# A change to a kernel

A Trainium2 kernel in Tile. Each change is traced through the code before it is run; then its result is given, and at the end why.

## The inputs

From the reference program:

~~~python
D_MODEL = 1024
BATCH = 1
SEQ = 1024
DEPTH = 1
GDN_HEADS = 4
GDN_HEAD_DIM = 128
GDN_WIDTH = GDN_HEADS * GDN_HEAD_DIM
GDN_CONV = 4
GDN_CHUNK = 64
DIL_HEADS = 8
DIL_HEAD_DIM = 64
DIL_WIDTH = DIL_HEADS * DIL_HEAD_DIM
DIL_PATTERNS = ((128, 1), (512, 4), (2048, 16))
BAND_BLOCK = 128
MIX_WIDTH = GDN_WIDTH + DIL_WIDTH
IN_COLS = 3 * GDN_WIDTH + GDN_WIDTH + 2 * GDN_HEADS + 3 * DIL_WIDTH
D_FF = 2816
FFN_CONV = 3
EPS = 1e-6
kernel_name = "hymba_gdn_dilated_convffn"
_drawn_inputs = setup_inputs
def setup_inputs(seed: int = 0) -> dict:
    key = jax.random.key(seed)
    ks = jax.random.split(key, 14)
    f32 = jnp.float32
    x = jax.random.normal(ks[0], (BATCH, SEQ, D_MODEL), f32)
    norm1_w = 1.0 + 0.02 * jax.random.normal(ks[1], (DEPTH, D_MODEL), f32)
    w_in = jax.random.normal(ks[2], (DEPTH, D_MODEL, IN_COLS), f32) * D_MODEL ** -0.5
    conv_qkv_w = jax.random.normal(ks[3], (DEPTH, GDN_CONV, 3 * GDN_WIDTH), f32) * GDN_CONV ** -0.5
    a_log = jnp.log(jax.random.uniform(ks[4], (DEPTH, GDN_HEADS), f32, 1.0, 16.0))
    dt = jnp.exp(jax.random.uniform(ks[5], (DEPTH, GDN_HEADS), f32, math.log(1e-3), math.log(1e-1)))
    dt_bias = dt + jnp.log(-jnp.expm1(-dt))
    gdn_norm_w = 1.0 + 0.02 * jax.random.normal(ks[6], (DEPTH, GDN_HEAD_DIM), f32)
    w_out = jax.random.normal(ks[7], (DEPTH, MIX_WIDTH, D_MODEL), f32) * MIX_WIDTH ** -0.5
    norm2_w = 1.0 + 0.02 * jax.random.normal(ks[8], (DEPTH, D_MODEL), f32)
    w_up = jax.random.normal(ks[9], (DEPTH, D_MODEL, 2 * D_FF), f32) * D_MODEL ** -0.5
    ffn_conv_w = jax.random.normal(ks[10], (DEPTH, FFN_CONV, 2 * D_FF), f32) * FFN_CONV ** -0.5
    w_down = jax.random.normal(ks[11], (DEPTH, D_FF, D_MODEL), f32) * D_FF ** -0.5
    final_norm_w = 1.0 + 0.02 * jax.random.normal(ks[12], (D_MODEL,), f32)
    return {"x": x, "norm1_w": norm1_w, "w_in": w_in, "conv_qkv_w": conv_qkv_w,
            "a_log": a_log, "dt_bias": dt_bias, "gdn_norm_w": gdn_norm_w, "w_out": w_out,
            "norm2_w": norm2_w, "w_up": w_up, "ffn_conv_w": ffn_conv_w, "w_down": w_down,
            "final_norm_w": final_norm_w}
def setup_inputs(seed=0):
    import zlib
    import numpy as np
    out = dict(_drawn_inputs(seed))
    spreads = {}
    factors = {'norm1_w': 3.633, 'gdn_norm_w': 6.476, 'norm2_w': 12.03, 'final_norm_w': 8.342}
    for name, (base, spread) in spreads.items():
        noise = np.random.default_rng([zlib.crc32(name.encode()), seed]).standard_normal(out[name].shape)
        drawn = base * np.exp(spread * noise) if base else spread * noise
        out[name] = __import__('jax').numpy.asarray(drawn.astype(out[name].dtype))
    for name, factor in factors.items():
        out[name] = (out[name] * factor).astype(out[name].dtype)
    return out
~~~

## The kernel

This version passes the check below. Parts that the changes do not touch are left out, as marked.

~~~python
import numpy as np
from contextlib import ExitStack
import concourse.bass as bass
import concourse.tile as tile
from concourse import mybir
F32 = mybir.dt.float32
F32R = mybir.dt.float32r
AF = mybir.ActivationFunctionType
OP = mybir.AluOpType
AX = mybir.AxisListType
PSUM = bass.MemoryType.PSUM
DRAM = bass.MemoryType.DRAM
P = 128
S = 1024
KT = 8
H = 4
NCH = 8
FT = 22
NEG = -1.0e30
APART = 0.5
KSLACK = 1.0
EPS = 1e-6
SLOTS = {"kT": 2, "kU": 2, "dv": 2, "dw": 2, "kt": 4, "uy": 5, "qa": 4, "ev": 2, "go": 2, "Xa": 7, "Xb": 9}
TURNS = {"kT*": ("kT", "kU"), "dv*": ("dv", "dw"), "X": ("Xa",) * 7 + ("Xb",) * 9}
HTAGS = ("kU", "kU", "dw", "dw", "kt", "kt", "kt", "kt", "uy", "uy", "uy", "uy", "uy", "qa", "qa", "qa", "qa",
# ... lines 26 to 28 left out
PTAGS = ("Xb",) * 9 + ("Xa",) * 2
TOKEN = "pe"
SLACK = 3.0
HOP = 0.5
ASLACK = 1.2
MSLACK = 1.5
PSLACK = 0.5
TSLACK = -1.0, -1.1
SSLACK = -1.0
URGENT = 400
VISITS = ((("a0",),), (("a1", "b0"),), (("a2", "b1"), ("c0",)), (("a3", "b2"), ("c1", "d0")),
          (("b3",), ("c2", "d1")), (("c3", "d2"),), (("d3",),))
VISITS = [[[(s[0], int(s[1])) for s in run] for run in visit] for visit in VISITS]
DENSE = ([("k", 3), ("V", 0), ("V", 1)] + [(c, h) for h in range(4) for c in "qv"]
         + [("a", p, i) for p in range(4) for i in range(2)] + [("z", h) for h in range(4)])
class Weave:
    def __init__(self):
        self.pe = 0.0
        self.free = {}
        self.ready = {}
        self.made = {}
        self.used = {}
        self.rings = {}
        self.streams = []
        self.done = set()
    def add(self, level, gen):
        self.streams.append([self.pe, level, len(self.streams), gen])
    def slot(self, tile, tag, bufs):
        ring = self.rings.setdefault(tag, [])
        name = tile.tensor.name
        self.ready[name] = self.used.get(ring[-bufs], 0.0) if len(ring) >= bufs else 0.0
        ring.append(name)
        return tile
    def slot_free(self, tag, bufs):
        ring = self.rings.get(tag, [])
        return self.used.get(ring[-bufs], 0.0) - self.pe if len(ring) >= bufs else 0.0
    def account(self, engine, us, outs, ins, lag):
        names = [a.tensor.name for a in outs + ins]
        free = max(self.free.get(engine, 0.0), self.pe)
        t = max([free] + [d.get(n, 0.0) for n in names for d in (self.ready, self.made)]) + us
        self.free[engine] = free + us
        for n in names:
            self.used[n] = max(self.used.get(n, 0.0), t + lag)
        for a in outs:
            self.ready[a.tensor.name] = t + lag
    def product(self, us, out, *ins):
        names = [a.tensor.name for a in ins] + [out.tensor.name]
        self.pe = max([self.pe] + [self.ready.get(n, 0.0) for n in names]) + us
        for n in names:
            self.used[n] = max(self.used.get(n, 0.0), self.pe + 0.25)
        self.made[out.tensor.name] = self.pe + 0.25
    def need(self, *tiles, slack=0.0):
        return max([0.0] + [self.ready.get(t.tensor.name, 0.0) for t in tiles]) - self.pe + slack
    def until(self, name):
        while name not in self.done:
            yield 0.3
    def run(self):
        idle = 0
        while self.streams:
            ready = [s for s in self.streams if s[0] <= self.pe]
            if not ready:
                self.pe = min(s[0] for s in self.streams)
                idle += 1
# ... lines 92 to 101 left out
class Engine:
    def __init__(self, wv, eng, name, fixed, per, lag=0.28, first=None):
        self.args = wv, eng, name, fixed, per, lag, first
    def __getattr__(self, op):
        wv, eng, name, fixed, per, lag, first = self.args
        def call(*a, **kw):
            aps = [x for x in a + tuple(kw.values()) if hasattr(x, "tensor")]
            acc = [kw["accum_out"]] if "accum_out" in kw else []
            n = float(np.prod(aps[0].shape[1:]))
            us = 0.3 + 0.165 * n if kw.get("op") == OP.pow else fixed + per * n
            if "func" not in kw and acc and name == "scalar" and a[2] == AF.Square:
                us += 0.15
            wv.account(name, us, aps[:1] + acc, aps[1:], lag)
            if first is None:
                return getattr(eng, op)(*a, **kw)
            with first(offset=URGENT):
                return getattr(eng, op)(*a, **kw)
        return call
def hybrid_layer(tc, I, out):
    nc = tc.nc
    wv = Weave()
# ... lines 123 to 131 left out
    cp = es.enter_context(tc.tile_pool(name="cp", bufs=1))
    wp = es.enter_context(tc.tile_pool(name="wp", bufs=1))
    lp = es.enter_context(tc.tile_pool(name="lp", bufs=1))
    sp = es.enter_context(tc.tile_pool(name="sp", bufs=1))
    pp_ = es.enter_context(tc.tile_pool(name="pp", bufs=2, space=PSUM))
    dp = es.enter_context(tc.tile_pool(name="dp", bufs=1, space=DRAM))
    def tile_(pool, shape, dt, name, tag, bufs):
        return wv.slot(pool.tile(list(shape), dt, name=name, tag=tag, bufs=bufs), tag, bufs)
    turns = {}
    def A(name, tag, dt=F32, shape=(P, 1024)):
        if tag in TURNS:
            i = turns[tag] = turns.get(tag, -1) + 1
            tag = TURNS[tag][i % len(TURNS[tag])]
        return tile_(lp, shape, dt, name, tag, SLOTS[tag])
    def X(name, dt=F32R):
        return A(name, "X", dt)
    def const(name, shape, src=None):
        t = cp.tile(list(shape), F32, name=name)
        if src is not None:
            sy.dma_start(t, src)
        return t
    order = mybir.DependencyInfo(mybir.DependencyClass.NoSync, mybir.DependencyReason.DATA)
    def after(inst, anchor, reason="keeps a slot free until it is needed"):
        tc.add_manual_dep(inst.ins, anchor.ins.name, order, reason=reason)
    def mm(dst, lhs, rhs, us, start=True, stop=True, **kw):
        tc.stamp_issue_order_token(nc.tensor.matmul(dst, lhs, rhs, start=start, stop=stop, **kw).ins, TOKEN)
        wv.product(us, dst, lhs, rhs)
    def tp(dst, src, idt=None, us=0.11):
        tc.stamp_issue_order_token(nc.tensor.transpose(dst, src, ident if idt is None else idt).ins, TOKEN)
        wv.product(us, dst, src)
    def mm3(dst, lhs, rhs, first, last, **kw):
        us = 0.2135 * rhs[0].shape[-1] / 512
        mm(dst, lhs[0], rhs[0], us, first, False, **kw)
        mm(dst, lhs[0], rhs[1], us, False, False, **kw)
        mm(dst, lhs[1], rhs[0], us, False, last, **kw)
    last = {}
    def split(src, hi, lo):
        last["whi"] = ac.activation(hi, src, AF.Copy)
        return ve.tensor_tensor(lo, src, hi.bitcast(F32), op=OP.subtract)
    def raw_weight(src, n=1024):
        st = tile_(wp, [P, n], F32, "wst", "wst", 2)
        sy.dma_start(st, src)
        return st
    def weight(src, n=1024, st=None, spare=False):
        if st is None:
            st = raw_weight(src, n)
        hi = tile_(wp, [P, n], F32R, "whi", "whi", 2)
        lo = tile_(wp, [P, n], F32R, "wlo", "wlo", 2)
        if spare:
            ac.activation(hi, st, AF.Copy)
            po_.tensor_tensor(lo, st, hi.bitcast(F32), op=OP.subtract)
        else:
            split(st, hi, lo)
        return hi, lo
    def wk_by_halves(src):
        st = raw_weight(src)
        hi = tile_(wp, [P, 1024], F32R, "whi", "whi", 2)
        lo = tile_(wp, [P, 1024], F32R, "wlo", "wlo", 2)
        for h in range(2):
            sl = half(h)
            ua.activation(hi[:, sl], st[:, sl], AF.Copy)
            uv.tensor_tensor(lo[:, sl], st[:, sl], hi[:, sl].bitcast(F32), op=OP.subtract)
        return [t.rearrange("p (k m) -> p k m", k=KT) for t in (hi, lo)]
    def wk(src, st=None):
        return [t.rearrange("p (k m) -> p k m", k=KT) for t in weight(src, st=st)]
# ... lines 197 to 202 left out
    def rsqrt(dst, src, n):
        po_.tensor_tensor(dst, src, mhalf[:, :n], op=OP.pow)
    mixer = dp.tile([8, P, S], F32, name="mixer")
    mdram = dp.tile([H, 32, 1024], F32, name="mdram")
    gdram = dp.tile([NCH * H, P], F32, name="gdram")
    xdram = dp.tile([H, 32, 1024], F32, name="xdram")
    xtdram = dp.tile([H, 32, 1024], F32, name="xtdram")
    apark = dp.tile([4, 2, P, S], F32, name="apark")
    vpark = dp.tile([S, 512], F32, name="vpark")
    qpark = dp.tile([H, P, S], F32, name="qpark")
    atpark = dp.tile([H, P, S], F32, name="atpark")
    ddram = dp.tile([7, 8, P], F32, name="ddram")
    ndram = dp.tile([S], F32, name="ndram")
    odram = dp.tile([H, 32, 4 * S], F32, name="odram")
    xpark = dp.tile([KT, P, S], F32, name="xpark")
    upark = dp.tile([FT, P, S], F32, name="upark")
    def bank(tag, name="ps"):
        return tile_(pp_, (P, 512), F32, name, tag, 2)
    def next_bank(tag, *tiles, slack=0.0):
        while max(wv.need(*tiles), wv.slot_free(tag, 2)) + slack > 1e-3:
            yield max(wv.need(*tiles), wv.slot_free(tag, 2)) + slack
        return bank(tag)
    def half(i):
        return slice(i * 512, i * 512 + 512)
    def v8(t):
        return t.rearrange("p (c t) -> p c t", c=NCH)
# ... lines 229 to 233 left out
    def split_x(xt, k, sl):
        hi, lo = xs[k]
        inst = ua.activation(hi[:, sl], xt[:, sl], AF.Copy, scale=n1[:, k:k + 1])
        if k == 0:
            after(inst, his[0] if sl.start else whis[0], "in the order of arrival")
        if k == 1:
            after(inst, whis[1], "the weights come first")
        his[k:] = [inst]
        lo_of[0] = uv.scalar_tensor_tensor(lo[:, sl], xt[:, sl], n1[:, k:k + 1], hi[:, sl].bitcast(F32), op0=OP.mult,
                                           op1=OP.subtract)
    def split_first(src, hi, lo):
        whis.append(ua.activation(hi, src, AF.Copy))
        if len(whis) == 3:
            after(whis[2], his[1], "in the order of arrival")
        return uv.tensor_tensor(lo, src, hi.bitcast(F32), op=OP.subtract)
    his, los, lo_of, sqs, whis = [], [], [None], [], []
    def square(k, hi, lo):
        sq = A("sq", "qa")
        late = "the products wait for the splits first"
        after(ac.activation(sq, xts[k], AF.Square), hi, late)
        sqs.append(sq)
        if k == 1:
            after(ve.tensor_tensor(acc, sqs[0], sq, op=OP.add), lo, late)
        elif k > 1:
            after(ve.tensor_tensor(acc, acc, sq, op=OP.add), lo, late)
    for k in range(KT):
        xt = A("xt", ("kT*", "dv*")[k % 2])
        xts.append(xt)
        if k % 2 == 0:
            wst = tile_(wp, [P, 2, 384], F32, "wst", "wst", 2) if k < 4 else A("wst", "ev", shape=(P, 2, 384))
            whi, wlo = [A(nm, "uy", F32R, (P, 2, 384)) if k < 4 else A(nm, "kt", F32R, (P, 2, 384))
                        for nm in ("whi", "wlo")]
            wk0.append((whi, wlo))
        xs.append((X("xhi"), X("xlo")))
        if k == 0:
            sy.dma_start(wst[:, 0, :], I["w0"][0, :, 0])
# ... lines 270 to 276 left out
        else:
# ... lines 278 to 286 left out
            split_x(xt, k, slice(0, S))
        los.append(lo_of[0])
        if k > 1:
            square(k - 2, his[k], los[k])
# ... lines 291 to 338 left out
        yield wv.need(acc, slack=11.0)
# ... lines 340 to 357 left out
    beta = sp.tile([P, NCH, H], F32, name="beta")
    gc = sp.tile([P, NCH, H], F32, name="gc")
    ngam = sp.tile([P, NCH, H], F32, name="ngam")
    ngc = sp.tile([P, NCH, H], F32, name="ngc")
    def gates():
# ... lines 363 to 370 left out
        yield wv.need(barow, slack=2.0)
        pt = yield from next_bank("atr", barow)
        for c in range(NCH):
            mm(pt[:, c * 8:(c + 1) * 8], barow[:, c * P:(c + 1) * P], sel, 0.215)
            if c % 2:
                yield APART
        yield from wv.until("rst")
        ba = sp.tile([P, NCH, 8], F32, name="ba")
        ve.tensor_tensor(ba, pt[:, :64].rearrange("p (c j) -> p c j", c=NCH),
# ... lines 380 to 383 left out
        zt = sp.tile([P, NCH, H], F32, name="zt")
        ve.tensor_tensor(zt, ba[:, :, H:], dtb[:, None, :].to_broadcast([P, NCH, H]), op=OP.add)
        az = sp.tile([P, NCH, H], F32, name="az")
# ... lines 387 to 390 left out
        ea = sp.tile([P, H], F32, name="ea")
        ac.activation(ea, alog, AF.Exp)
        g = sp.tile([P, NCH, H], F32, name="g")
# ... lines 394 to 407 left out
    def scaled(pair, name, by_class=False, tag="ev", t=None, hs=(0, 1)):
        if t is None:
            t = A(name, tag)
        for h in hs:
            sl = half(h)
            if by_class:
                ve.tensor_tensor(t[:, sl].rearrange("p (n c u) -> p n u c", n=4, c=4),
                                        pair[h].rearrange("p (n u c) -> p n u c", n=4, c=4),
                                        rstdB[:, sl].rearrange("p (n u c) -> p n u c", n=4, c=4), op=OP.mult)
            else:
                ve.tensor_tensor(t[:, sl], pair[h], rstdB[:, sl], op=OP.mult)
        return t
    klast = []
    kends = {}
    def conv_silu(xr, j, name, tag):
# ... lines 423 to 432 left out
        th = ac.activation(xr, y, AF.Tanh, scale=0.5)
        klast.append(ve.scalar_tensor_tensor(y, xr, 1.0, y, op0=OP.add, op1=OP.mult))
        kends[j - 4] = th, klast[-1]
        return y
    def silu2(xr, name):
        y = A(name, "ev")
        ac.activation(y, xr, AF.Tanh, scale=0.5)
        ve.scalar_tensor_tensor(y, y, 1.0, xr, op0=OP.add, op1=OP.mult)
        return y
    def small(name, bufs=2):
        return tile_(sp, (P, NCH), F32, name, name, bufs)
    G = [dict() for _ in range(H)]
    T = {}
    gated = {}
    def first_keys():
        xr = [scaled(pst[2 * h:2 * h + 2], "xr", tag=("ev", "ev", "qa")[h]) for h in range(3)]
        for h in range(3):
            T["k", h] = conv_silu(xr[h], 4 + h, "kT", "kT*")
            wv.add(3, kprep(h))
            yield wv.need(T["k", h])
    def dense():
        yield from wv.until("first")
        yield from wv.until("norms")
        wv.add(2, first_keys())
        srcs, tiles = [], 0
        for col in DENSE:
            if col[0] == "V":
                srcs += [I["wv"][j] for j in range(4)]
            else:
                srcs.append(I["wi"][tiles])
                tiles += 1
        place = [0]
        raw = [raw_weight(srcs[0])]
        nxt = [weight(None, st=raw.pop())]
        raw.append(raw_weight(srcs[1]))
        def take():
            w = nxt.pop()
            i = place[0] = place[0] + 1
            if i < len(srcs):
                nxt.append(weight(None, st=raw.pop(), spare=i >= 17))
            if i + 1 < len(srcs):
                raw.append(raw_weight(srcs[i + 1]))
            return w
        def values_by_token(g):
# ... lines 477 to 493 left out
        for i, col in enumerate(DENSE):
# ... lines 495 to 498 left out
            if kind == "z":
                yield from wv.until(("o", h))
            w = [t.rearrange("p (k m) -> p k m", k=KT) for t in take()]
            pair = []
            for hh in range(2):
                pt = bank("hf")
                yield wv.need(pt, *w)
                for k in range(KT):
                    mm3(pt, [t[:, k, :] for t in w], [t[:, half(hh)] for t in xs[k]], k == 0, k == KT - 1)
                    yield 0.0
                pair.append(pt)
                if hh == 0:
                    xr = A("aqkv" if kind == "a" else "xr", "go" if kind == "k" else "ev")
# ... lines 512 to 531 left out
    def tokens(src, dst, scale=None, ss=None):
        for hh in range(2):
            pt = yield from next_bank("atr", src)
            for c in range(4):
                i = 4 * hh + c
                tp(pt[:, c * P:(c + 1) * P], src[:, i * P:(i + 1) * P])
            if dst is not None and scale is None:
                ua.activation(dst[:, half(hh)], pt, AF.Copy)
            for c in range(4):
                i = 4 * hh + c
                if scale is not None:
                    ua.activation(dst[:, i * P:(i + 1) * P], pt[:, c * P:(c + 1) * P], AF.Copy,
                                         scale=scale[:, i:i + 1])
                if ss is not None:
                    sq = tile_(sp, [P, P], F32, "sq", ("osq", "w2", "w3", "r2", "r3", "w1", "r1", "w0")[i], 1)
                    ua.activation(sq, pt[:, c * P:(c + 1) * P], AF.Square, accum_out=ss[:, i:i + 1])
        return dst
    def kprep(h):
        d = G[h]
        kT = T["k", h]
        yield from wv.until("gates")
        yield wv.need(gc)
        dec = A("dec", ("dv", "dw")[h % 2])
# ... lines 555 to 562 left out
        def decays():
            for c in range(NCH):
                inst = ac.activation(v8(dec)[:, c, :], v8(dec)[:, c, :], AF.Exp, bias=ngc[:, c, h:h + 1])
                after(inst, kends[h][0], late)
                if h:
                    after(inst, last["whi"], "products wait for the weights first")
# ... lines 569 to 575 left out
        yield wv.need(kT, slack=SLACK + 1.5 * (h == 0))
# ... lines 577 to 602 left out
        d.update(kT=kT, dec=dec, ge=ge, nk=nk, bp=bp, ke=ke, um=um)
# ... lines 604 to 606 left out
    def qprep(h, qT):
        d = G[h]
        yield from wv.until(("k", h))
        yield wv.need(qT, slack=SLACK)
        ssq = small("ssq")
# ... lines 612 to 615 left out
        at = A("at", "qa", shape=(P, NCH, P))
# ... lines 617 to 631 left out
    def vprep(h, vT):
        yield from wv.until(("q", h))
        yield wv.need(vT, slack=SLACK)
        G[h]["vtok"] = yield from tokens(vT, A("vtok", ("dv", "dw")[h % 2]), G[h]["nk"])
        wv.done.add(("v", h))
# ... lines 637 to 658 left out
    def merges(anchor):
        yield wv.need(xdram)
        yts = [G[h].pop("um") for h in range(H)]
        x64 = []
        for pair in range(2):
# ... lines 664 to 671 left out
                xtd = xtdram[2 * pair + e].rearrange("(c r) (j i) -> r j c i", r=4, j=32)
                for r in range(4):
                    b = slice(32 * r, 32 * r + 32)
                    sy.dma_start(yts[2 * pair + e][b, :, b], xtd[r])
        halves = [(slice(64 * p, 64 * p + 32), slice(64 * p + 32, 64 * p + 64)) for p in range(2)]
        lo, up = slice(0, 64), slice(64, 128)
        w1, w2 = {}, {}
        def v3(b, n):
            return b[:, :NCH * n].rearrange("p (c j) -> p c j", c=NCH)
        def step_a(h, c, o):
            for a, b in halves:
                mm(o[b, c, :], yts[h][a, c, b], x64[h][a, c, 0:32], 0.016)
        def step_b(h, c, o):
            for a, b in halves:
                mm(o[a, c, :], w1[h][b, c, :], yts[h][b, c, b], 0.016)
            b = halves[0][1]
            mm(o[b, c, :], yts[h][b, c, b], w1[h][b, c, :], 0.016)
        def step_c(h, c, o):
            mm(o[up, c, :], yts[h][lo, c, up], x64[h][lo, c, :], 0.076)
        def step_d(h, c, o):
            mm(o[lo, c, :], w2[h][up, c, :], yts[h][up, c, up], 0.076)
        def move_a(h, o):
            w = w1[h] = tile_(sp, [P, NCH, 32], F32, "w1", "t2", 2)
            ac.activation(w[halves[0][1]], o[halves[0][1]], AF.Copy)
            ve.tensor_copy(w[halves[1][1]], o[halves[1][1]])
        def move_b(h, o):
            for a, b in halves:
                ac.activation(yts[h][a, :, b], o[a], AF.Copy, scale=-1.0)
            ve.tensor_scalar(x64[h][32:64, :, 0:32], o[32:64], -1.0, None, op0=OP.mult)
        def move_c(h, o):
            w = w2[h] = tile_(sp, [P, NCH, 64], F32, "w2", "t2", 2)
            ac.activation(w[up], o[up], AF.Copy)
        def move_d(h, o):
            ve.tensor_scalar(yts[h][lo, :, up], o[lo], -1.0, None, op0=OP.mult)
            G[h]["yt"] = yts[h]
            wv.done.add(("m", h))
        parts = {"a": (step_a, move_a, 32, "asc"), "b": (step_b, move_b, 32, "ch"),
                 "c": (step_c, move_c, 64, "asc"), "d": (step_d, move_d, 64, "ch")}
        reads = {"a": lambda h: (yts[h], x64[h]), "b": lambda h: (w1[h], yts[h]),
                 "c": lambda h: (yts[h], x64[h]), "d": lambda h: (w2[h], yts[h])}
        for visit in VISITS:
            for run in visit:
                for p, h in run:
                    while wv.need(*reads[p](h)) + (p != "a") * MSLACK > 1e-3:
                        yield wv.need(*reads[p](h)) + (p != "a") * MSLACK
            for run in visit:
                outs = [v3(bank(parts[p][3]), parts[p][2]) for p, h in run]
                for c in range(NCH):
                    for (p, h), o in zip(run, outs):
                        parts[p][0](h, c, o)
                for (p, h), o in zip(run, outs):
                    parts[p][1](h, o)
            yield 0.05
    def chain_load(h, s):
        t = A("qat", "go" if s == 1 and h < 2 else "qa", shape=(P, 2, 512))
        sy.dma_start(t[:, 0, :], qpark[h][:, half(s)])
        sy.dma_start(t[:, 1, :], atpark[h][:, half(s)])
        return t
    ct = []
    def chain(h):
        for i in range(H):
            yield from wv.until(("m", i))
            yield from wv.until(("v", i))
        d = G[h]
        kT, ktok, vtok, yt, ge, rq, gq, ke = [d[n] for n in ("kT", "ktok", "vtok", "yt", "ge", "rq", "gq", "ke")]
        if not ct:
            ct.append(A("ct", "uy", shape=(P, 8, P)))
        sts = ct[0][:, 2 * h:2 * h + 2, :]
        qa = chain_load(h, 0)
        ps = bank(("asc", "ch")[h // 2])
        ms = small("ms", 4)
        tg = str(h)
        st = None
        for c in range(NCH):
            cs = slice(c * P, (c + 1) * P)
            if c == 2 and h < 2:
                qb = chain_load(h, 1)
            if c == 3 and h >= 2:
                yield from wv.until(("c", h - 2, 3))
                qb = chain_load(h, 1)
            if c == 4:
                qa = qb
            qT, at = [qa[:, i, (c % 4) * P:(c % 4 + 1) * P] for i in range(2)]
            if c == 0:
                r = vtok[:, cs]
                yield wv.need(ps, vtok, yt)
            else:
                yield wv.need(ps, st, slack=HOP)
                mm(ps[:, 0:P], kT[:, cs], st, 0.215)
                r = tile_(sp, [P, P], F32, "r", "r" + tg, 1)
                uv.scalar_tensor_tensor(r, ps[:, 0:P], ngam[:, c, h:h + 1], vtok[:, cs], op0=OP.mult, op1=OP.add)
                yield wv.need(r, slack=HOP)
            mm(ps[:, P:2 * P], yt[:, c, :], r, 0.215)
            w = tile_(sp, [P, P], F32, "w", "w" + tg, 1)
            if c < NCH - 1:
                wke = tile_(sp, [P, P], F32, "wke", "r" + tg, 1)
                uv.tensor_scalar(wke, ps[:, P:2 * P], ke[:, c:c + 1], None, op0=OP.mult)
            ua.activation(w, ps[:, P:2 * P], AF.Copy)
            if c < NCH - 1:
                yield wv.need(wke, slack=HOP)
                mm(ps[:, 2 * P:3 * P], ktok[:, cs], wke, 0.215)
                sn = sts[:, c % 2, :]
                if c == 0:
                    uv.tensor_copy(sn, ps[:, 2 * P:3 * P])
                else:
                    uv.scalar_tensor_tensor(sn, st, ge[:, c:c + 1], ps[:, 2 * P:3 * P], op0=OP.mult, op1=OP.add)
            yield wv.need(w, qa, slack=HOP)
            po = yield from next_bank("atr")
            if c:
                mm(po[:, P:2 * P], qT, st, 0.215)
            mm(po[:, :P], at, w, 0.215)
            ua.activation(vtok[:, cs], po[:, :P], AF.Copy, scale=rq[:, c:c + 1])
            if c:
                uv.scalar_tensor_tensor(vtok[:, cs], po[:, P:2 * P], gq[:, c:c + 1], vtok[:, cs], op0=OP.mult,
                                        op1=OP.add)
            if c < NCH - 1:
                st = sn
            osq = tile_(sp, [P, P], F32, "osq", "osq", 1)
            ua.activation(osq, vtok[:, cs], AF.Square, accum_out=ms[:, c:c + 1])
            wv.done.add(("c", h, c))
        ve.tensor_scalar(ms, ms, 1.0 / 128, EPS, op0=OP.mult, op1=OP.add)
        rsqrt(ms, ms, NCH)
        po_.tensor_tensor(v8(vtok), v8(vtok), ms[:, :, None].to_broadcast([P, NCH, P]), op=OP.mult)
        wv.add(1, finish(h, vtok))
    def finish(h, osb):
        yield wv.need(osb)
        for hh in range(2):
            ot = tile_(sp, [P, 512], F32, "ot", "t2", 2)
            for c in range(4):
                ve.transpose(ot[:, c * P:c * P + P], osb[:, (4 * hh + c) * P:(4 * hh + c + 1) * P])
            to = odram[h].rearrange("j (f b i) -> b j f i", f=32, b=4)[:, :, 16 * hh:16 * hh + 16]
            for b in range(4):
                sq.dma_start(to[b], ot[32 * b:32 * b + 32].rearrange("p (f i) -> p f i", i=32))
        wv.done.add(("o", h))
    def by_block(t):
        return t.rearrange("p (n c u) -> p n c u", n=NCH, c=4)
    def att_load(pi):
        qT, kT = [A(nm, "uy") for nm in ("qT", "kT")]
        for i, t in enumerate((qT, kT)):
            sy.dma_start(t, apark[pi, i])
        vn, vc = A("vn", "kt"), A("vc", "kt")
        cols = slice(pi * P, (pi + 1) * P)
        by_class = vpark.rearrange("(n u c) d -> c u n d", n=NCH, c=4)
        for c in range(4):
            sy.dma_start(v8(vn)[32 * c:32 * c + 32], by_class[c][:, :, cols])
        rows = vpark.rearrange("(b p c) d -> b p c d", b=2, c=4)
        for b in range(2):
            sy.dma_start(vc.rearrange("p (b c d) -> p b c d", b=2, c=4)[:, b], rows[b][:, :, cols])
        return qT, kT, vn, vc
    HALVES = (slice(0, 64), slice(64, 128))
    def attention():
        for h in range(2):
            yield from wv.until(("c", h, NCH - 1))
        mk = A("mk", "go", shape=(P, 448))
        sy.dma_start(mk, I["mk"])
        dns = [tile_(sp, [P, 32], F32, "dn", f"dn{i}", 1) for i in range(2)]
        for t in dns:
            po_.memset(t, 1.0)
        for h in range(H):
            yield from wv.until(("o", h))
        for g in range(2):
            yield from wv.until(("V", g))
        yield from wv.until(("a", 0, 1))
        cur = att_load(0)
        def scores(pair, slack):
            for it, tag in zip(pair, ("asc", "atr")):
                n = it["n"]
                it["k0"] = max(n - 1, 0) * P
                it["near"] = (n + 1) * P - it["k0"]
                it["far"] = max(n - 1, 0) * 32
                it["wd"] = it["far"] + it["near"]
                it["ps"] = [bank(tag) for _ in range(2)]
            yield wv.need(*pair[0]["ps"], slack=slack)
            yield wv.need(pair[0]["q"], pair[0]["k"])
            for it in pair:
                n, k0, far, wd = it["n"], it["k0"], it["far"], it["wd"]
                for e, er in enumerate(HALVES):
                    mm(it["ps"][e][:, far:wd], it["q"][er, n * P:(n + 1) * P], it["k"][er, k0:k0 + wd - far],
                       0.00085 * (wd - far))
            for it in pair:
                n, far = it["n"], it["far"]
                for c in range(4 if far else 0):
                    o = slice(32 * c, 32 * c + 32)
                    for e, er in enumerate(HALVES):
                        mm(it["ps"][e][o, :far].rearrange("p (n u) -> p n u", u=32),
                           it["q"][er, n * P + 32 * c:n * P + 32 * c + 32], by_block(it["k"])[er, :far // 32, c, :],
                           0.00022 * far, tile_position=(64 * e, 32 * c))
                softmax(it)
        def softmax(it):
            pss, wd = it.pop("ps"), it["wd"]
            sm = it["sm"] = A("sm", "dv*", shape=(P, 2, 512))
            mx = tile_(sp, [P, 4], F32, "mx", "mx", 4)
            mn, den = mx[:, :2], mx[:, 2:]
            for e in range(2):
                uv.tensor_tensor_reduce(out=sm[:, e, :wd], in0=pss[e][:, :wd], in1=mk[:, 448 - wd:], scale=-0.125,
                                        scalar=-NEG, op0=OP.add, op1=OP.min, accum_out=mn[:, e:e + 1])
            for e in range(2):
                ua.activation(sm[:, e, :wd], sm[:, e, :wd], AF.Exp, bias=mn[:, e:e + 1], scale=-1.0,
                              accum_out=den[:, e:e + 1])
            it["den"] = den
        def ready_to_turn(pair):
            return max(wv.need(it["sm"], slack=t) for it, t in zip(pair, TSLACK))
        def turn(pair):
            pts = A("pt", "dv*", shape=(P, 2, 2, 256))
            for b, (it, tag) in enumerate(zip(pair, ("asc", "atr"))):
                sm, near, far, u, den = it["sm"], it["near"], it["far"], it["u"], it["den"]
                nn, nf = near // P, -(-far // P)
                pt = it["pt"] = pts[:, b]
                pps = [bank(tag) for _ in range(2)]
                pvs = [pp.rearrange("p (e i t) -> p e i t", e=2, t=64) for pp in pps]
                for e in range(2):
                    for i in range(nn + nf):
                        o = far + i * P if i < nn else (i - nn) * P
                        for pv, rr in zip(pvs, HALVES):
                            tp(pv[:, e, i, :], sm[rr, e, o:o + P], ident[rr, rr], 0.055)
                copies = uv.tensor_copy, lambda dst, src: ua.activation(dst, src, AF.Copy)
                for pv, rr, copy in zip(pvs, HALVES, copies):
                    copy(pt.rearrange("p e (i t) -> p e i t", t=P)[:, :, :nn, rr], pv[:, :, :nn, :])
                    for i in range(nf):
                        rows = min(it["far"] - i * P, P)
                        copy(it["pb"][i][:rows, :, u, rr], pv[:rows, :, nn + i, :])
                g = it["g"]
                if g["n"] < 7:
                    uv.reciprocal(dns[g["n"] % 2][:, 2 * u:2 * u + 2], den)
                    continue
                rd = it["rd"] = tile_(sp, [P, P], F32, "rd", ("r0", "r1", "w0", "w1")[u], 1)
                uv.reciprocal(den, den)
                po_.tensor_copy(rd.rearrange("p (e d) -> p e d", e=2), den[:, :, None].to_broadcast([P, 2, 64]))
            g = pair[0]["g"]
            if g["n"] < 7 and pair[1]["u"] == 3:
                dt = tile_(sp, [P, 32], F32, "dt", "dt", 2)
                ve.transpose(dt, dns[g["n"] % 2])
                to = ddram[g["n"]]
                for b in range(4):
                    sq.dma_start(to[:, 32 * b:32 * b + 32], dt[32 * b:32 * b + 8, :])
                rT = g["rT"] = tile_(sp, [P, 512], F32, "rT", "t2", 2)
                for e, er in enumerate(HALVES):
                    src = to.rearrange("(u e) t -> e u t", e=2)[e]
                    sq.dma_start(rT[er].rearrange("p (u t) -> p u t", u=4),
                                 bass.AP(tensor=src.tensor, offset=src.offset, ap=[[0, 64]] + list(src.ap)))
        def spread(pair):
            g = pair[0]["g"]
            if g["n"] < 7:
                return
            yield wv.need(g["rb"], *[it["rd"] for it in pair])
            for it in pair:
                tp(g["rb"][:, it["u"] * P:(it["u"] + 1) * P], it["rd"])
            if pair[1]["u"] == 3:
                g["rT"] = tile_(sp, [P, 512], F32, "rT", "t2", 2)
                ac.activation(g["rT"], g["rb"], AF.Copy)
        def values(pair):
            po = pair[0]["g"]["po"]
            yield wv.need(po, pair[0]["pt"], slack=-PSLACK)
            for it in pair:
                u = it["u"]
                for i in range(it["near"] // P):
                    for e, er in enumerate(HALVES):
                        mm(po[er, u * P:(u + 1) * P], v8(it["vn"])[:, it["k0"] // P + i, er],
                           it["pt"][:, e, i * P:(i + 1) * P], 0.11, u == 0 and i == 0, False, skip_group_check=True)
        def merge_classes(g):
            vcv = g["vc"].rearrange("p (b c d) -> p b c d", b=2, c=4)
            po, hh = g["po"], g["hh"]
            yield wv.need(*g["pb"], slack=-PSLACK)
            parts = (((0, 128, 0), (1, 64, 2)) if hh else ((0, 64, 2),))
            for b, rows, u in parts:
                for c in range(4):
                    for e, er in enumerate(HALVES):
                        mm(po[er].rearrange("p (u t) -> p u t", u=4)[:, u:, 32 * c:32 * c + 32],
                           vcv[:rows, b, c, er], g["pb"][b][:rows, e, u:, 32 * c:32 * c + 32], 0.11 - 0.028 * u,
                           False, c == 3 and b == hh, skip_group_check=True)
        def give(g):
            po, hh = g["po"], g["hh"]
            oT = tile_(sp, [P, 512], F32, "oT", "t2", 2)
            by = [t.rearrange("p (n c u) -> p n c u", n=4, c=4) for t in (po, g["rT"])]
            ve.tensor_tensor(oT.rearrange("p (n u c) -> p n c u", n=4, c=4), *by, op=OP.mult)
            if g["pi"] < 3 or hh == 0:
                sy.dma_start(mixer[4 + g["pi"]][:, half(hh)], oT)
            else:
                last["oT"] = oT
            if hh == 1:
                wv.done.add(("o", 4 + g["pi"]))
        pipe = [None, None]
        def advance(pair):
            older, newer = pipe
            if newer is not None:
                yield ready_to_turn(newer)
            if older is not None:
                g = older[0]["g"]
                if older[0]["u"] == 0:
                    g.update(po=bank("ch"))
                    if g["n"] == 7:
                        g.update(rb=bank("ch"))
                yield from spread(older)
            if newer is not None:
                turn(newer)
            if older is not None:
                yield from values(older)
                if older[1]["u"] == 3:
                    yield from merge_classes(g)
                    give(g)
            if pair is not None:
                yield from scores(pair, 0.3 if older is None else SSLACK)
            pipe[:] = newer, pair
        for pi in range(4):
            q, k, vn, vc = cur
            for hh in range(2):
                if hh == 1 and pi < 3:
                    yield from wv.until(("a", pi + 1, 1))
                    cur = att_load(pi + 1)
                pb = [A("pb", "qa", shape=(P, 2, 4, P)) for _ in range(1 + hh)]
                if pi == 3 and hh == 1:
                    wv.done.add("last group")
                for rows, b in (((slice(96, 128), 0), (slice(32, 64), 1)) if hh else ((slice(32, 64), 0),)):
                    po_.memset(pb[b][rows, :, 0 if b < hh else 2, :], 0.0)
                g = dict(pb=pb, hh=hh, pi=pi, vc=vc, n=2 * pi + hh)
                for u in (0, 2):
                    yield from advance([dict(n=4 * hh + i, u=i, q=q, k=k, vn=vn, pb=pb, g=g)
                                        for i in (u, u + 1)])
        for _ in range(2):
            yield from advance(None)
        wv.done.add("attention")
    ots = {}
    x1 = {}
    MORDER = (0, 4, 1, 5, 2, 6, 3, 7)
    def load_residual(m):
        x1[m] = A("x1", "kT")
        sy.dma_start(x1[m], I["xT"][m * P:(m + 1) * P, :])
    def mixer_splits():
        yield from wv.until("dense")
        load_residual(MORDER[0])
        load_residual(MORDER[1])
        wv.done.add("residual")
        for i in range(8):
            yield from wv.until(("o", i))
            ots[i] = (X("ohi"), X("olo"))
            if i < H:
                split(gated[i], *ots[i])
            else:
                src = A("ot", "ev")
                for h in range(2):
                    sl = half(h)
                    if i < 7 or h == 0:
                        sy.dma_start(src[:, sl], mixer[i][:, sl])
                    split(src[:, sl] if i < 7 or h == 0 else last["oT"], *[t[:, sl] for t in ots[i]])
            yield wv.need(*ots[i])
            wv.done.add(("ot", i))
    fcw = tile_(sp, (P, 2 * FT, 3), F32, "fcw", "fcw", 1)
    sy.dma_start(fcw, I["fcw"])
    n2 = const("n2", [P, KT], I["n2"])
    fw = const("fw", [P, KT], I["fw"])
    def out_proj():
        yield from wv.until("dense")
        ws = [wk(I["wo"][m]) for m in MORDER[:2]]
        yield from wv.until("last group")
        yield from wv.until("residual")
        pts = {}
        todo = [(k, j) for k in range(8) for j in range(2)]
        while todo:
            now = [a for a in todo if ("ot", a[0]) in wv.done and (a[1] == 0 or "attention" in wv.done)]
            if not now:
                yield 0.3
                continue
            k, j = now[0]
            todo.remove(now[0])
            m, w = MORDER[j], ws[j]
            if m not in pts:
                pts[m] = [bank(("hf", "ch")[j]) for _ in range(2)]
            for h in range(2):
                yield wv.need(pts[m][h], *w, *ots[k])
                mm3(pts[m][h], [t[:, k, :] for t in w], [t[:, half(h)] for t in ots[k]], k == 0, k == 7)
        for j, m in enumerate(MORDER):
            w = ws.pop(0)
            for h in range(2):
                if j > 1:
                    pt = bank("hf")
                    yield wv.need(pt, *w)
                    for k in range(8):
                        mm3(pt, [t[:, k, :] for t in w], [t[:, half(h)] for t in ots[k]], k == 0, k == 7)
                        yield 0.0
                else:
                    pt = pts[m][h]
                ve.tensor_tensor(x1[m][:, half(h)], x1[m][:, half(h)], pt, op=OP.add)
            if j + 2 < 8:
                ws.append((wk_by_halves if j == 0 else wk)(I["wo"][MORDER[j + 2]]))
                load_residual(MORDER[j + 2])
            elif j == 6:
                up_first()
                wv.done.add("last weights")
            residual(m)
        wv.done.add("proj")
    hb = {}
    B = {n: [None] * 4 for n in ("B11", "B21", "B22", "T1", "T2", "T3", "T4")}
    hcount = [0]
    def block(name, tag):
        t = A(name, tag, F32R, (P, 2, 512))
        return t[:, 0, :], t[:, 1, :]
    def hblock(name, i):
        b = B[name][i] = block(name, HTAGS[hcount[0]])
        hcount[0] += 1
        return b
    def split_block(b, src):
        return [ac.activation(b[0], src, AF.Copy),
                ve.tensor_tensor(b[1], src, b[0].bitcast(F32), op=OP.subtract)]
    def residual(m):
        sy.dma_start(xpark[m], x1[m])
        t = hb[m] = A("hb", "dv")
        for h in range(2):
            ac.activation(t[:, half(h)], x1[m][:, half(h)], AF.Copy, scale=n2[:, m:m + 1])
        i = m % 4
        if m < 4:
            split_block(hblock("B11", i), t[:, half(0)])
            t1 = tile_(sp, [P, 512], F32, "t1s", "t2", 2)
            ve.tensor_tensor(t1, t[:, half(1)], t[:, half(0)], op=OP.subtract)
            split_block(hblock("T1", i), t1)
        else:
            (b11, b12), (b21, b22) = [[x[:, half(h)] for h in range(2)] for x in (hb[i], t)]
            ve.tensor_tensor(b12, b22, b12, op=OP.subtract)
            ve.tensor_tensor(b11, b12, b11, op=OP.add)
            split_block(hblock("T2", i), b11)
            split_block(hblock("B21", i), b21)
            split_block(hblock("T3", i), b12)
            ve.tensor_tensor(b21, b21, b11, op=OP.subtract)
            split_block(hblock("T4", i), b21)
            split_block(hblock("B22", i), b22)
        for h in range(2):
# ... lines 1097 to 1115 left out
    W = {}
    raws = {}
    def load_up(n):
        raws[n] = []
        for gu in range(2):
            t = tile_(wp, [P, 1024], F32, "wst", "wst" if gu == 0 or n == 0 else "whi", 2)
            sy.dma_start(t, I["wu"][n, gu])
            raws[n].append(t)
    def up_weights(n, names):
        g, u = raws[n]
# ... lines 1126 to 1128 left out
        def combine(dst, a, b, op):
            made.append(ve.tensor_tensor(dst, a, b, op=op))
        if "A11" in names:
            if n == 0:
# ... lines 1133 to 1158 left out
    def up_first():
        load_up(0)
        up_weights(0, ("A11", "S1"))
    PRODUCTS = {"P1": ("A11", "B11"), "P2": ("A12", "B21"), "P3": ("S4", "B22"), "P4": ("A22", "T4"),
                "P5": ("S1", "T1"), "P6": ("S2", "T2"), "P7": ("S3", "T3")}
    def up_product(n, name, pt, first=True, last=True, ks=range(4)):
        wn, hn = PRODUCTS[name]
        w = W[n][wn]
        for k in ks:
            yield wv.need(pt, w[0], w[1], *B[hn][k][:2])
            mm3(pt, [t[:, k * P:(k + 1) * P] for t in w[:2]], B[hn][k][:2], first and k == 0, last and k == 3,
                skip_group_check=True)
    def up(n, before):
# ... lines 1172 to 1175 left out
        ac.activation(p1, pa, AF.Copy)
        if before is not None:
            yield from before()
        pc = bank("ch", "pc")
        if before is None:
            yield from up_product(n, "P5", pc, True, False)
            pd = bank("hf", "pd")
# ... lines 1183 to 1185 left out
        last["u2"] = ac.activation(u2, pa, AF.Copy)
        if before is None:
            rms2_power()
        else:
            yield from up_product(n, "P5", pc, True, False)
        yield from up_product(n, "P7", pa, False, False)
        if before is None:
            yield from up_product(n, "P2", pd, False, ks=(3,))
        else:
# ... lines 1195 to 1202 left out
        def rest():
            yield from up_product(n, "P3", pc, False)
            ve.tensor_tensor(xg[:, half(1)], u2, pc, op=OP.add)
            del W[n]
            up_tail(n, xg, xu)
        ve.tensor_tensor(xu, xu, rstdB, op=OP.mult)
        last["rest"] = rest
    def up_tail(n, xg, xu):
        ys = []
        for gu, xr in ((1, xu), (0, xg)):
# ... lines 1213 to 1217 left out
            for d in (1, 2):
                ve.scalar_tensor_tensor(y[:, d:], xr[:, :S - d], fcw[:, j, 2 - d:3 - d], y[:, d:],
                                               op0=OP.mult, op1=OP.add)
            ys.append(y)
        yu, yg = ys
        ac.activation(yg, yg, AF.Silu)
        ve.tensor_tensor(yg, yg, yu, op=OP.mult)
        sy.dma_start(upark[n], yg)
    UORDER = ("A11", "S1", "S2", "S3", "A12", "S4", "A22")
    def mlp_up():
        yield from wv.until("last weights")
        yield from wv.until("proj")
        up_weights(0, ("A12", "S2", "A22", "S3", "S4"))
        rest = None
# ... lines 1232 to 1241 left out
    HT = FT // 2
# ... lines 1243 to 1246 left out
    LAST = 5
    wcount = [0]
    def wd_tile(name="wd"):
        wcount[0] += 1
        return tile_(wp, [P, 2, 512], F32, name, ("wst", "whi", "wlo")[wcount[0] % 3], 2)
    def raw_tile(src):
        t = wd_tile()
        sy.dma_start(t, src)
        return t
    def wd_rows(j, mg):
        v = I["wd"].rearrange("(e j p) c -> j p e c", e=2, p=P)
        return v[j, :, :, mg * 512:mg * 512 + 512]
    def acts(name, tag, j, hh):
        t = A(name, tag, shape=(P, 2, 512))
        sy.dma_start(t, upark.rearrange("(e j) p t -> j p e t", e=2)[j, :, :, half(hh)])
        return t
    def split_pair(src):
        hi, lo = [], []
        for d in (hi, lo):
            d.append(A("pr", PTAGS[pcount[0] % len(PTAGS)], F32R, (P, 2, 512)))
            pcount[0] += 1
        made = split_block((hi[0], lo[0]), src)
        highs.append(made[0])
        lows.append(made[1])
        return [(hi[0][:, i, :], lo[0][:, i, :]) for i in range(2)]
    def split_one(src, tag=None):
        if tag is None:
            tag = PTAGS[pcount[0] % len(PTAGS)]
            pcount[0] += 1
        t = A("pr", tag, F32R, (P, 2, 512))
        b = t[:, 0, :], t[:, 1, :]
        lows.append(split_block(b, src)[1])
        return b
    highs, lows, added = [], [], []
    def behind(inst, n):
        after(inst, added[n], "the banks of the stage are added first")
# ... lines 1283 to 1328 left out
    def load_x1(mg, hh):
        for m in range(4 * mg, 4 * mg + 4):
            if not hh:
                x1h[m] = A("x1h", ("kT", "kT", "dv", "dv", "Xa", "Xa", "Xa", "Xa")[m])
            sy.dma_start(x1h[m][:, half(hh)], xpark[m][:, half(hh)])
    def down(pd, i, op, sl, first, last_):
        (whi, wlo), (hhi, hlo) = op
        c = slice(i * P, (i + 1) * P)
        mm3(pd[:, sl], (whi[:, c], wlo[:, c]), (hhi[:, sl], hlo[:, sl]), first, last_, skip_group_check=True)
    def part(m, hh, sl):
        return slice(512 * hh + sl.start, 512 * hh + sl.stop)
    def add_to(pd, m, hh, sl):
        x = x1h[m][:, part(m, hh, sl)]
        added.append(ve.tensor_tensor(x, x, pd[:, sl], op=OP.add))
        return added[-1]
    def complete(m, hh, sl, apart=False):
        sp_ = part(m, hh, sl)
        x = x1h[m][:, sp_]
        sq = tile_(sp, [P, 512], F32, "sq3", "t2", 2)
        ac.activation(sq[:, sl] if m else rstdB[:, sp_], x, AF.Square)
        if apart:
            return sq
        if m:
            ve.tensor_tensor(rstdB[:, sp_], rstdB[:, sp_], sq[:, sl], op=OP.add)
    def mean_of(hh, sl, tag, more=None):
        n_ = (sl.stop - sl.start) // P
        ss = bank(tag)
        for src, o in ((rstdB, 512 * hh + sl.start), (more, sl.start)):
            if src is not None:
                for c in range(n_):
                    mm(ss[:, c:c + 1], src[:, o + c * P:o + c * P + P], ones[:, :1], 0.215,
                       src is rstdB and (c == 0 or more is None), src is more or more is None, skip_group_check=True)
        rs = tile_(sp, [P, 4], F32, "rs3", "rs3", 2)
        uv.tensor_scalar(rs[:, :n_], ss[:, :n_], 1.0 / 1024, EPS, op0=OP.mult, op1=OP.add)
        rsqrt(rs[:, :n_], rs[:, :n_], n_)
        return rs
    def turned(rs, sl, tag):
        pb = bank(tag)
        for c in range((sl.stop - sl.start) // P):
            tp(pb[:, c * P:(c + 1) * P], rs[:, c:c + 1].to_broadcast([P, P]))
        return pb
    def scale_out(hh, sl, pb, ms=range(8), queues=(sy,), anchor=None):
        for m in ms:
            x = x1h[m][:, part(m, hh, sl)]
            inst = ve.scalar_tensor_tensor(x, x, fw[:, m:m + 1], pb[:, :sl.stop - sl.start], op0=OP.mult, op1=OP.mult)
            if anchor is not None:
                after(inst, anchor, "the sums of the last banks go first")
            queues[m % len(queues)].dma_start(out[m * P:(m + 1) * P, part(m, hh, sl)], x)
    def final_norm(hh, sl, tags, between=None):
        rs = mean_of(hh, sl, tags[0])
        if between is not None:
            between()
        scale_out(hh, sl, turned(rs, sl, tags[1]))
    STEPS = [(s_, j) for s_ in range(4) for j in range(HT)]
    XLOADS = {6: (0, 0), 12: (1, 0), 14: (0, 1), 16: (1, 1)}
    ADDS = (((0, 0), (0, 0)), ((0, 1), (1, 1)), ((1, 1), (0, 1)))
    def mlp_down():
        yield from wv.until("up")
        whole = slice(0, 512)
        pa = [bank(t, "dw") for t in ("asc", "atr") for _ in range(2)]
# ... lines 1389 to 1413 left out
        def last_product(i, sl):
            for j in range(HT - LAST, HT):
                down(pa[i], i, ops[3, j][0], sl, False, j == HT - 1)
            total = add_to(pa[i], 4 + i, 0, sl)
            return total, complete(4 + i, 0, sl, sl.start > 0 and i == 3)
# ... lines 1419 to 1449 left out
    def tile_of(c):
        return w[:, c:c + 128].reshape(8, 128, 128).transpose(1, 0, 2).reshape(128, 1024)
# ... lines 1452 to 1454 left out
    wv = w[:, 3080:3592].reshape(4, 2, 128, 512).transpose(0, 2, 1, 3).reshape(4, 128, 1024)
# ... lines 1456 to 1484 left out
def kernel(**inputs):
    import concourse.bacc as bacc
    from concourse.bass_utils import run_bass_kernel_spmd
    arrays = host_inputs(inputs)
    nc = bacc.Bacc("TRN2", target_bir_lowering=False, num_devices=1)
    I = {n: nc.dram_tensor(f"in_{n}", a.shape, mybir.dt.from_np(a.dtype), kind="ExternalInput").ap()
         for n, a in arrays.items()}
    out = nc.dram_tensor("out_xT", (1024, S), F32, kind="ExternalOutput").ap()
    with tile.TileContext(nc, schedule_with_timeline_sim=True) as tc:
        hybrid_layer(tc, I, out)
    r = run_bass_kernel_spmd(nc, [{f"in_{n}": a for n, a in arrays.items()}], core_ids=[0])
    return np.ascontiguousarray(r.results[0]["out_xT"].T).reshape(1, S, 1024)
~~~

## The check

Each version is built for the chip and then run in the instruction-level simulator with its race detector on. The run must end, and the outputs must be finite and agree with the reference within bounds. A version can fail by a data race, a semaphore race, a deadlock, NaN or inf, wrong values, a read of memory that it has not written, or a refusal by the build. The simulator fills memory that was never written with NaN and refuses most reads of bytes that still belong to an earlier tile. Tile gives a tile its slot at its first write; tiles of one tag take their slots in the order in which the code first writes them, while other ready work may be reordered; a deadlock over slots is found when the kernel is built.

## Change 1, to the kernel above

~~~diff
--- before.py
+++ after.py
@@ -794,8 +794,11 @@
         po_.tensor_tensor(v8(vtok), v8(vtok), ms[:, :, None].to_broadcast([P, NCH, P]), op=OP.mult)
         wv.add(1, finish(h, vtok))
     def finish(h, osb):
+        for i in (2, 3):
+            yield from wv.until(("c", i, NCH - 1))
         yield wv.need(osb)
         for hh in range(2):
+            yield 0.3
             ot = tile_(sp, [P, 512], F32, "ot", "t2", 2)
             for c in range(4):
                 ve.transpose(ot[:, c * P:c * P + P], osb[:, (4 * hh + c) * P:(4 * hh + c + 1) * P])
@@ -897,6 +900,7 @@
                 rd = it["rd"] = tile_(sp, [P, P], F32, "rd", ("r0", "r1", "w0", "w1")[u], 1)
                 uv.reciprocal(den, den)
                 po_.tensor_copy(rd.rearrange("p (e d) -> p e d", e=2), den[:, :, None].to_broadcast([P, 2, 64]))
+        def rows_out(pair):
             g = pair[0]["g"]
             if g["n"] < 7 and pair[1]["u"] == 3:
                 dt = tile_(sp, [P, 32], F32, "dt", "dt", 2)
@@ -951,6 +955,7 @@
             if hh == 1:
                 wv.done.add(("o", 4 + g["pi"]))
         pipe = [None, None]
+        ungiven = []
         def advance(pair):
             older, newer = pipe
             if newer is not None:
@@ -964,11 +969,18 @@
                 yield from spread(older)
             if newer is not None:
                 turn(newer)
+            while ungiven:
+                give(ungiven.pop())
+            if newer is not None:
+                rows_out(newer)
             if older is not None:
                 yield from values(older)
                 if older[1]["u"] == 3:
                     yield from merge_classes(g)
-                    give(g)
+                    if g["n"] < 6:
+                        ungiven.append(g)
+                    else:
+                        give(g)
             if pair is not None:
                 yield from scores(pair, 0.3 if older is None else SSLACK)
             pipe[:] = newer, pair
~~~

### Trace

1. The hunks, in order.
 - `finish`: two `until` waits on `("c", 2, 7)` and `("c", 3, 7)`, plus a `yield 0.3` before each `ot` (tag "t2", 2 slots).
 - `turn`: its tail becomes `rows_out(pair)`, with tiles `dt` (tag "dt"), `rT` ("t2"), `ddram`, `dns`.
 - `ungiven = []` is added beside `pipe`.
 - `advance`: `give(g)` (reads PSUM `po`, tag "ch", 2 banks, and `rT`; writes `oT`, "t2") is deferred for n < 6 to the next call. There it sits between `turn(newer)` and `rows_out(newer)`.

2. Can the new waits in `finish` never be met? `("c", h, c)` is added at the foot of every chunk in `chain`. Chains 2 and 3 wait for `("m", i)`, `("v", i)` and, at c == 3, `("c", h - 2, 3)`. None of these is set by `finish`. For h = 3 itself, `("c", 3, 7)` is added before `wv.add(1, finish(h, vtok))`, and chain 2 runs independently. `until` yields 0.3 each time, so the emitter's clock moves. Chains never wait on `("o", h)`, so no printed wait closes a circle.

3. Who waits on the later `("o", h)`? The z columns of `dense` and `attention` do. `attention` first takes `mk` ("go") after `("c", 0, 7)` and `("c", 1, 7)`, writes it by DMA at once, and then waits for all four `("o", h)`. "go" has 2 slots. The `qb` tiles of chains 0 and 1 held them, and their last reads precede those two flags. What z allocates is left out and is not judged. `attention` also waits for `("a", 0, 1)`, which `DENSE` places before any z.

4. Does a delayed `finish` lose its input? `osb` is `vtok`, in "dv" or "dw", 2 slots each, 4 tiles in all. The next printed tiles of those tags are `sm` and `pts` ("dv*"), allocated by `attention` after every `("o", h)`, thus after every `ve.transpose` of `osb` has been written in the code. The slot release covers those reads.

5. Could the four interleaved `finish` streams jam "t2"? The new yield stands before `tile_`. Between the allocation of `ot` and its four DMAs there is no yield, so each `ot` is written and read before another is asked for. A third `ot` waits for the DMAs of the first, which depend on nothing later. This closes on the position of the `yield`.

6. Names in the split functions. In `turn`, `g = it["g"]` remains in the loop for `dns[g["n"] % 2]`. `rows_out` sets its own `g = pair[0]["g"]`, and `dns`, `sq`, `ddram` and `HALVES` come from the enclosing scopes. `sq` is the queue `finish` also uses. The local `sq` names of `square` and `tokens` are in other functions. `ungiven` is mutated only by `append` and `pop`, so it needs no `nonlocal`.

7. The pipeline by hand, with A_n the u = 0 pair and B_n the u = 2 pair.
 - advance(A0): scores only. advance(B0): newer A0, `turn(A0)`; `rows_out(A0)` does nothing, since `pair[1]["u"]` is 1.
 - advance(A1): older A0, newer B0. po0 is taken, `turn(B0)` runs, `rows_out(B0)` makes rT0, `values(A0)` follows.
 - advance(B1): older B0, newer A1. `turn(A1)`, values, merge, group 0 appended.
 - advance(A2): older A1, newer B1. `bank("ch")` returns po1, `turn(B1)`, `give(0)` makes oT0, `rows_out(B1)` makes rT1, then `values(A1)` writes po1.

8. Does "t2" now meet itself? The order is rT0, oT0, rT1, oT1, as before the change. rT1 takes rT0's slot, whose last reader, the multiply of `give(0)`, already stands in front. Were `rows_out` called first, the order would be rT0, rT1, oT0, and oT0 would wait for the rT0 that it reads itself. The placement of `while ungiven` avoids that.

9. Does `give(0)` read a po that was overwritten? po0 and po1 occupy the two "ch" banks. po2 is taken in advance(A3), and its first write in `values(A2)` follows `give(0)` in advance(A2). Between merge and give, po0 gets no matmul. po1's first matmul has start set, and the Trainium skill's PSUM page limits that clearing to the bank holding the output, so po0's data stays.

10. The last trips.
 - advance(B6): older B5, so n = 5 is appended.
 - advance(A7): older A6, newer B6. po6 takes po4's slot, already given. `give(5)` runs, then rT6 is made.
 - advance(B7): older B6, so n = 6 fails `g["n"] < 6` and `give(6)` runs at once.
 - first advance(None): older A7, newer B7. rb, first written in `spread`, takes po5's bank and po7 takes po6's bank, and `give(6)` has already read po6. `spread` may write rb safely.
 - second advance(None): older B7, newer None. `spread` makes rT7, and `give(7)` makes oT7.

 "t2" ends oT5, rT6, oT6, rT7, oT7. No group stays in `ungiven`: the last appended is 5, popped in advance(A7).

11. Are the denominators still right? `rows_out(B_n)` transposes `dns[n % 2]` after all four reciprocals of group n. Group n + 2 writes that tile two groups later, tracked as a write after a read. `turn(A_{n+1})` writes the other tile. `give(n)` finds `g["rT"]` set one advance of its own group earlier than needed.

12. Consumers of `mixer`. `("o", 4 + pi)` is still set in `give` after `dma_start`. For pi = 2 it is set in advance(A7), and `mixer_splits` only polls until then. "last group" is set before advance(A7), but `out_proj` does not require ("o", 6) in order to start; its `todo` loop yields. Column j = 1 takes "ch" banks only after "attention", when po7 has been given.

13. rT is now held over one more advance. Could another stream's "t2" tile slip between rT_n and oT_n and make oT_n wait on rT_n's slot? Of the printed users, `merges` and `finish` end before `attention` goes on past `("o", h)`; `residual` follows the whole `todo` loop, and `complete` follows `proj`. The z part of `dense` is left out, so it is not decided here. That interval already contained yields before the change.

14. Engine legality: no new kind of instruction or operand appears, only moved ones. `give` stays on `ve` with one PSUM input, `po`, beside SBUF `rT`. The pool totals are unchanged.

15. Weighing: no fault follows from the printed lines. The riskiest moved access is the late read of po_n and rT_n. It is closed by `while ungiven` standing before `rows_out(newer)` and before `values(older)`. The remaining doubt is an unseen "t2" or "go" allocation in the z part. The forecast is that the version passes.

Verdict before the run: it passes the check (chance of passing: 85 in 100).

### Result

The version passed the check. It also gave the right result on a Trainium2 chip.

## Why change 1 passed

A near version deadlocked:

~~~text
DeadlockException: Deadlock detected!
Tile x1_5252 (needed by I-5253, InstDMACopy from kernel.py::116) is waiting for a slot of tag 'kT' of pool 'lp' (bufs=2); all of that tag's slots are held by og_4758, og_5181.
Tile whi_4082 (needed by I-4084, InstActivation from kernel.py::116) is waiting for a slot of tag 'whi' (without tag= or offset=, a tile's tag is its name) of pool 'wp' (bufs=2); all of that tag's slots are held by whi_3309, whi_3644.
Tile oT_3724 (needed by I-3725, InstTensorTensor from kernel.py::116) is waiting for a slot of tag 't2' of pool 'sp' (bufs=2); all of that tag's slots are held by rT_3489, rT_3721.
[cut]
~~~

From that version to this one:

~~~diff
--- before.py
+++ after.py
@@ -901,4 +901,5 @@
                 uv.reciprocal(den, den)
                 po_.tensor_copy(rd.rearrange("p (e d) -> p e d", e=2), den[:, :, None].to_broadcast([P, 2, 64]))
+        def rows_out(pair):
             g = pair[0]["g"]
             if g["n"] < 7 and pair[1]["u"] == 3:
@@ -971,4 +972,6 @@
             while ungiven:
                 give(ungiven.pop())
+            if newer is not None:
+                rows_out(newer)
             if older is not None:
                 yield from values(older)
~~~

The weak point is tag "t2" of pool `sp`, which has 2 slots. For groups below 6 the change moves `give(g)` into a later `advance`, where `rows_out(newer)` also takes a "t2" tile. With `while ungiven: give(ungiven.pop())` in front of `rows_out(newer)`, the order stays rT0, oT0, rT1, oT1. rT1 then reuses the slot of rT0, whose last reader, the multiply in `give`, is already written.

The near version kept those lines inside `turn`, which runs before the `while` loop. Its order was rT0, rT1, oT0. The message shows this: oT_3724 waits on 't2' while rT_3489 and rT_3721 hold both slots. The multiply that writes oT is what reads the older rT, so that slot cannot be freed first. That rT_3489 belongs to group 0 is likely; the message names no group. The waits of x1_5252 and whi_4082 are likely consequences.

The deciding rule, from the check's text and the message, is that tiles of one tag take slots at first write in code order. Before change 1, for these groups, `give(g)` ran in the call before the next `rT` was made, which protected the same lines. A larger bound than `g["n"] < 6` was not run.

The trace in hindsight. Step 8 decided it: it lists rT0, oT0, rT1, oT1 and foresees that calling `rows_out` first would leave oT0 waiting on the rT0 it reads, which is the near version's message. Steps 7 and 10 recount correctly.

Step 11 is false in "set one advance of its own group earlier than needed": rT0 is made in advance(A1) and read by `give(0)` in advance(A2), two calls later. For group 6 it is one call. The conclusion is unaffected. Step 3's list of who waits on `("o", h)` is incomplete: `mixer_splits` waits on it too, but only after "dense", so nothing changes there either.

Steps 3 and 13 left open what the z part of `dense`, partly left out, takes from "go" and "t2". The passing run shows that no deadlock arises there in this build.

To carry over. When a consumer is deferred into the step that makes the next producer's tile, and its output shares a two-slot tag with its input, list the tag's first writes in code order. Check that the consumer's output comes before the next producer's tile.
